# A change to a kernel

A Trainium2 kernel in raw Bass. Each change is traced through the code before it is run; then its result is given, and at the end why.

## The inputs

From the reference program:

~~~python
D_MODEL = 1024
BATCH = 1
SEQ = 1024
DEPTH = 1
N_MEM = 256
GDN_HEADS = 4
GDN_HEAD_DIM = 128
GDN_CONV = 4
GDN_CHUNK = 64
SWA_HEADS = 8
SWA_HEAD_DIM = 64
DILATED_BRANCHES = ((128, 1), (512, 4), (2048, 16))
SWA_BLOCK = 128
MEM_HEADS = 4
MEM_HEAD_DIM = D_MODEL // MEM_HEADS
D_FF = 2816
EPS = 1e-6
GDN_W = GDN_HEADS * GDN_HEAD_DIM
SWA_W = SWA_HEADS * SWA_HEAD_DIM
MIX_W = GDN_W + SWA_W
IN_SIZES = (GDN_W, GDN_W, GDN_W, GDN_W, GDN_HEADS, GDN_HEADS, SWA_W, SWA_W, SWA_W)
IN_COLS = sum(IN_SIZES)
IN_SPLITS = tuple(int(c) for c in np.cumsum(IN_SIZES)[:-1])
kernel_name = "hybrid_gdn_dilated_alibi_macaron_sandwich"
_drawn_inputs = setup_inputs
def setup_inputs(seed: int = 0) -> dict:
    key = jax.random.key(seed)
    ks = iter(jax.random.split(key, 40))
    nrm = lambda shape, fan_in: jax.random.normal(next(ks), shape, jnp.float32) * (fan_in ** -0.5)
    gain = lambda n: 1.0 + 0.05 * jax.random.normal(next(ks), (DEPTH, n), jnp.float32)
    x = jax.random.normal(next(ks), (BATCH, SEQ, D_MODEL), jnp.float32)
    mem = jax.random.normal(next(ks), (BATCH, N_MEM, D_MODEL), jnp.float32)
    a_log = jnp.log(jax.random.uniform(next(ks), (DEPTH, GDN_HEADS), jnp.float32, 1.0, 16.0))
    dt = jnp.exp(jax.random.uniform(next(ks), (DEPTH, GDN_HEADS), jnp.float32,
                                    np.log(1e-3), np.log(1e-1)))
    dt_bias = dt + jnp.log(-jnp.expm1(-dt))
    return {
        "x": x,
        "mem": mem,
        "ffn1_pre_g": gain(D_MODEL),
        "ffn1_w_gate": nrm((DEPTH, D_MODEL, D_FF), D_MODEL),
        "ffn1_w_up": nrm((DEPTH, D_MODEL, D_FF), D_MODEL),
        "ffn1_w_down": nrm((DEPTH, D_FF, D_MODEL), D_FF),
        "ffn1_post_g": gain(D_MODEL),
        "mix_pre_g": gain(D_MODEL),
        "w_in": nrm((DEPTH, D_MODEL, IN_COLS), D_MODEL),
        "gdn_conv_w": nrm((DEPTH, GDN_CONV, 3 * GDN_W), GDN_CONV),
        "gdn_a_log": a_log,
        "gdn_dt_bias": dt_bias,
        "gdn_norm_g": gain(GDN_HEAD_DIM),
        "w_out": nrm((DEPTH, MIX_W, D_MODEL), MIX_W),
        "mix_post_g": gain(D_MODEL),
        "mem_pre_g": gain(D_MODEL),
        "mem_kv_g": gain(D_MODEL),
        "mem_wq": nrm((DEPTH, D_MODEL, D_MODEL), D_MODEL),
        "mem_wk": nrm((DEPTH, D_MODEL, D_MODEL), D_MODEL),
        "mem_wv": nrm((DEPTH, D_MODEL, D_MODEL), D_MODEL),
        "mem_wo": nrm((DEPTH, D_MODEL, D_MODEL), D_MODEL),
        "mem_post_g": gain(D_MODEL),
        "ffn2_pre_g": gain(D_MODEL),
        "ffn2_w_gate": nrm((DEPTH, D_MODEL, D_FF), D_MODEL),
        "ffn2_w_up": nrm((DEPTH, D_MODEL, D_FF), D_MODEL),
        "ffn2_w_down": nrm((DEPTH, D_FF, D_MODEL), D_FF),
        "ffn2_post_g": gain(D_MODEL),
    }
def setup_inputs(seed=0):
    import zlib
    import numpy as np
    out = dict(_drawn_inputs(seed))
    spreads = {}
    factors = {'ffn2_pre_g': 2.937, 'ffn2_post_g': 4.208}
    for name, (base, spread) in spreads.items():
        noise = np.random.default_rng([zlib.crc32(name.encode()), seed]).standard_normal(out[name].shape)
        drawn = base * np.exp(spread * noise) if base else spread * noise
        out[name] = __import__('jax').numpy.asarray(drawn.astype(out[name].dtype))
    for name, factor in factors.items():
        out[name] = (out[name] * factor).astype(out[name].dtype)
    return out
~~~

## The kernel

This version passes the check below. Parts that the changes do not touch are left out, as marked.

~~~python
from contextlib import ExitStack
import math
import concourse.bass as bass
from concourse import mybir
F32 = mybir.dt.float32
F32R = mybir.dt.float32r
I32 = mybir.dt.int32
ACT = mybir.ActivationFunctionType
ALU = mybir.AluOpType
AXX = mybir.AxisListType.X
P = 128
D = 1024
# ... lines 13 to 15 left out
KT = D // P
TOK = 512
HALVES = S // TOK
TT = TOK // P
# ... lines 20 to 22 left out
EPS = 1e-6
GH, GD = 4, 128
AH, AD = 8, 64
GW = GH * GD
AB0 = 4 * GW
QB0 = AB0 + 2 * GH
LEVELS = (2, 4, 8, 16, 32, 64)
MH, MD = 4, 256
NEG = -1.0e30
FFN_STEPS = sum(CHUNKS) + len(CHUNKS) * (KT // 2)
GDN_STEPS = 2 * GW * 4 // (2 * P) // 2
ATT_STEPS = 3 * AH * AD // (2 * P)
MIX_STEPS = GDN_STEPS + 1 + ATT_STEPS + KT // 2
# ... lines 36 to 38 left out
MIX_0 = FFN1_0 + HALVES * FFN_STEPS
# ... lines 40 to 50 left out
def hybrid_layer(nc, t):
    ctx = ExitStack()
    with ctx:
        def sb(name, shape, dt=F32, scope=ctx):
            return scope.enter_context(nc.sbuf_tensor(name, shape, dt))
        def sem(name):
            return ctx.enter_context(nc.semaphore(name))
# ... lines 58 to 63 left out
        arena = sb("arena", [P, 16, 512])
        xn = arena[:, 0:8, :].rearrange("p (t c) n -> p t (c n)", t=TT)
        oT = arena[:, 8:16, :]
        ident = sb("ident", [P, P])
        ones = sb("ones", [P, P])
        tri_u = sb("tri_u", [P, P])
        tri_s = sb("tri_s", [P, P])
        m_lvl = sb("m_lvl", [P, 1 + len(LEVELS), P])
# ... lines 72 to 77 left out
        state = sb("state", [P, GH, GD])
# ... lines 79 to 83 left out
        half_pow = sb("half_pow", [P, 8])
        sm = sb("sm", [P, 24, 16])
# ... lines 86 to 91 left out
        cT, zT, kb0, vn0 = scoped([
            ("cT", [P, 12, TOK], F32), ("zT", [P, GH, TOK], F32),
# ... lines 94 to 97 left out
        kb1, vn1, qbT = cT[:, 0:4, :], cT[:, 4:8, :], cT[:, 8:12, :]
        kb = (kb0, kb1)
        vn = (vn0, vn1)
        def post_bufs(r):
            places = {1: (vn0[:, 0:2, :], vn0[:, 2:4, :], kb0[:, 0:2, :]),
                      2: (cT[:, 10:12, :], zT[:, 0:2, :], zT[:, 2:4, :]),
# ... lines 104 to 108 left out
            return arena[:, 0:8, :].rearrange("p a n -> p (a n)")[:, par * 2 * (TOK + 3):(par + 1) * 2 * (TOK + 3)].rearrange(
                "p (b n) -> p b n", b=2)
        def ptm(hd):
            return arena[:, 4 + 2 * (hd % 2):6 + 2 * (hd % 2), :]
        accp = [[ctx.enter_context(nc.psum_tensor(f"acc{a}{b}", [P, 512], F32)) for b in range(2)]
# ... lines 114 to 119 stand in the diff
            return [accp[0][0][:], accp[0][1][:]], accp[1][0][:], accp[1][1][:]
        LAST = ([FFN1_0 + (h + 1) * FFN_STEPS - 1 for h in range(HALVES)]
                + [MIX_0 + (h + 1) * MIX_STEPS - 1 for h in range(HALVES)]
                + [MEM_0 + (h + 1) * MEM_STEPS - 1 for h in range(HALVES)]
# ... lines 124 to 136 left out
        acc_free = sem("acc_free")
# ... lines 138 to 154 left out
        S_ = {n: sem(n) for n in (
            "ab_tr ab_sb ab_exp g_ok g_mm g_sb g_e g_be "
            "nat sq ssr v2 rs2 kq_n vb_ok em_x e_ok eb_ok kqt_tr kqt_sb kk a_ok t1 qk_ok u_tr u_sb "
            "as_ok lx lxs ly t_tr lu lt ks s_scl r_ok vnew vnew_sb o_mm st_ok o_ok o_sq o_ssr o_v o_rs on_ok "
            "on_tr mo_ok mx_hi mx_lo").split()}
# ... lines 160 to 165 left out
        def pairs_of(buf, s, second):
            return buf.rearrange("p (g t) -> p g t", t=2 * s)[:, :, s * second:s * second + s]
        def bc_h(v):
            return v.unsqueeze(2).to_broadcast([P, GH, P])
        def bc_m(m):
            return m.unsqueeze(1).to_broadcast([P, GH, P])
# ... lines 172 to 190 left out
        def _(sp):
            def load(p, par, blocks):
                if not isinstance(p, int) or p >= 2:
                    sp.wait_ge(w_lo_ok, p - 1)
                for dst, src in blocks:
                    sp.dma_start(dst, src).then_inc(w_landed[par], 16)
# ... lines 197 to 202 left out
            def ffn(p0, wg, wu, wd, before=None):
                f0 = 0
                for c, nf in enumerate(CHUNKS):
                    def up(p, j, par, f0=f0):
                        cs = slice((f0 + j) * P, (f0 + j + 1) * P) if isinstance(j, int) else bass.ds(j * P + f0 * P, P)
# ... lines 208 to 249 left out
        def _(pool):
# ... lines 251 to 278 left out
            def roots(ssq, rs, n0, n, own, own_n, done, scale=1.0 / D, eps=EPS):
                pool.tensor_scalar(rs[:, n0:n0 + n], ssq[:, n0:n0 + n], scale, eps, ALU.mult, ALU.add).then_inc(own, 1)
                pool.wait_ge(own, own_n)
                pool.tensor_tensor(rs[:, n0:n0 + n], rs[:, n0:n0 + n], half_pow[:, 0:n], ALU.pow).then_inc(done, 1)
# ... lines 283 to 285 left out
            def post(r):
# ... lines 287 to 289 left out
                elif r == 2:
                    pool.wait_ge(w_used, MIX_0 + MIX_STEPS - 3)
                elif r == 7:
                    pool.wait_ge(post_x, 7 * TT)
                name = ("ffn1_post_g", "mix_post_g", "mem_post_g", "ffn2_post_g")[r // 2]
                pool.dma_start(g_row, t[name][0].partition_broadcast(P)).then_inc(grow_in, 16)
                for k in range(TT):
                    n = r * TT + k
# ... lines 298 to 325 stand in the diff
                    pool.tensor_scalar(sm[:, 14, 0:4], sm[:, 14, 4:8], 1.0 / GD, EPS, ALU.mult, ALU.add).then_inc(S_["o_v"], 1)
                    pool.wait_ge(S_["o_v"], n + 1)
                    pool.tensor_tensor(sm[:, 14, 8:12], sm[:, 14, 0:4], half_pow[:, 0:4], ALU.pow).then_inc(S_["o_rs"], 1)
            def att(h):
# ... lines 330 to 332 left out
                for hd in range(AH):
# ... lines 334 to 342 left out
                    pool.tensor_scalar(bias, bias, 8.0 * 2.0 ** -(hd + 1), 0.0, ALU.mult, ALU.add).then_inc(B_["bias_i"], 1)
                    pool.wait_ge(B_["bias_i"], 3 * n + 2)
                    pool.wait_ge(B_["lm"], h + 1)
                    pool.tensor_tensor(bias, bias, arena[:, 12:14, :].rearrange("p a n -> p (a n)"), ALU.add).then_inc(B_["bias_i"], 1)
# ... lines 347 to 371 left out
        def _(pe):
# ... lines 373 to 378 left out
            def step(p, par, xh, xl, nk, n=TOK, blocks=2):
                pe.wait_ge(w_lo_ok, p + 1)
                if not isinstance(p, int) or p >= 2:
                    pe.wait_ge(acc_free, p - 1)
# ... lines 383 to 400 left out
            def post_tile(r, k):
                if k == 0:
                    pe.wait_ge(acc_free, LAST[r] + 1)
# ... lines 404 to 409 left out
            def first_down(p, nf, u0):
                par = p % 2
                pe.wait_ge(w_lo_ok, p + 1)
                pe.wait_ge(acc_free, p - 1)
# ... lines 414 to 448 left out
            def heads(buf):
                return buf.rearrange("p (h c) -> p h c", h=GH)
            def gdn(h):
                pe.wait_ge(acc_free, MIX_0 + h * MIX_STEPS + GDN_STEPS + 1)
                for l in range(TT):
                    last = pe.transpose(side[:, 0, l * 8:l * 8 + 8], arena[0:8, 15, l * P:(l + 1) * P], ident[0:8, 0:8])
                last.then_inc(S_["ab_tr"], 1)
                pe.wait_ge(S_["g_ok"], h + 1)
# ... lines 457 to 492 stand in the diff
                        m = 6 * n + v
                        pe.wait_ge(S_["as_ok"], m + 1)
                        if v:
                            pe.wait_ge(S_["lu"], m)
                        for hd in range(GH):
                            hs = slice(hd * P, (hd + 1) * P)
                            last = pe.matmul(pairs_of(side[:, 0, hs], s, 1), arena[:, 12 + v % 2, hs],
                                             pairs_of(arena[:, 10, hs], s, 1), start=True, stop=True)
                        last.then_inc(S_["lx"], 1)
                        if v:
                            for hd in range(GH):
                                hs = slice(hd * P, (hd + 1) * P)
                                last = pe.transpose(side[:, 2, hs], arena[:, 10, hs], ident[:])
                            last.then_inc(S_["t_tr"], 1)
                            pe.wait_ge(S_["lt"], 5 * n + v)
                        pe.wait_ge(S_["lxs"], m + 1)
# ... lines 509 to 541 stand in the diff
                    if l >= 2:
                        pe.wait_ge(B_["v_ok"], h * TT + l - 1)
                    else:
                        pe.wait_ge(S_["mo_ok"], (h + 1) * TT)
                    for b in range(4):
                        last = pe.transpose(side[:, l % 2, b * P:(b + 1) * P], arena[:, 8 + b, l * P:(l + 1) * P], ident[:])
# ... lines 548 to 550 left out
                def qk(u):
# ... lines 552 to 554 left out
                    rows = slice(64 * (hd % 2), 64 * (hd % 2) + 64)
# ... lines 556 to 563 left out
                def pv(u):
# ... lines 565 to 571 left out
                    for g in range(h + 1):
# ... lines 573 to 579 left out
                        if g == 0:
                            if u + 2 < len(units):
                                qk(u + 2)
                            if u >= 2:
                                pe.wait_ge(B_["o_ok"], n - 1)
# ... lines 585 to 593 left out
                pe.wait_ge(B_["o_ok"], (h + 1) * len(units))
# ... lines 595 to 602 left out
            def mem(h):
# ... lines 604 to 613 left out
                pe.wait_ge(acc_free, MEM_0 + h * MEM_STEPS + KT // 2)
# ... lines 615 to 645 left out
            for h in range(HALVES):
# ... lines 647 to 657 left out
                pe.wait_ge(acc_free, p + 1 + ATT_STEPS)
# ... lines 659 to 669 left out
            pe.wait_ge(acc_free, MEM_0)
# ... lines 671 to 697 left out
        def _(act):
# ... lines 699 to 706 left out
            def copy2(out, in_, s):
                act.activation(out, in_, ACT.Copy).then_inc(s, 1)
            def pre_a(q):
# ... lines 710 to 716 left out
                for k in range(nt):
                    src = memx[:, k, :] if q == 4 else x[:, (TT * (q % 2) if q < 4 else TT * ((q + 1) % 2)) + k, :]
                    if n0 + k:
                        act.wait_ge(pre_ssq, n0 + k)
                    act.activation(pre_junk, src, ACT.Square, accum_out=ssq_pre[:, n0 + k:n0 + k + 1]).then_inc(pre_ssq, 1)
# ... lines 722 to 729 left out
            def post_tile(r, k):
# ... lines 731 to 734 left out
                act.activation(post_bufs(r)[2], side[:, 2 * (k % 2):2 * (k % 2) + 2, :].rearrange("p a n -> p (a n)"),
                               ACT.Square, accum_out=ssq_post[:, n:n + 1]).then_inc(post_ssq, 1)
            def ffn(p0, r_prev, q_next):
                for c, nf in enumerate(CHUNKS):
                    def up(p, j, par):
                        prep(p + 1, 1 - par)
                        act.wait_ge(w_used, p + 1)
                        act.activation(sg[:, par, :], accp[par][0][:], ACT.Silu).then_inc(act_evac, 1)
                        act.wait_ge(acc_free, p + 1)
                        dst = act_hi[:, j, :] if isinstance(j, int) else act_hi[:, bass.ds(j, 1), :].rearrange("p a n -> p (a n)")
                        act.activation(dst, prod[:, par, :], ACT.Copy).then_inc(act_hi_ok, 1)
                    def down(p, j, par):
                        prep(p + 1, 1 - par)
                        if c == 0:
                            act.wait_ge(w_used, p + 1)
                            dst = oT[:, 2 * j, :] if isinstance(j, int) else oT[:, bass.ds(j * 2, 1), :].rearrange("p a n -> p (a n)")
                            act.activation(dst, accp[par][0][:], ACT.Copy).then_inc(act_evac, 1)
# ... lines 752 to 770 left out
            def plain(p0, n, dst, cols=TOK, r_prev=None, q_next=None):
                def body(p, j, par):
# ... lines 773 to 775 left out
                    act.activation(d, accp[par][0][:, 0:cols], ACT.Copy).then_inc(act_evac, 1)
# ... lines 777 to 785 left out
            def mix_in(h):
                p0 = MIX_0 + h * MIX_STEPS
                for j in range(6):
# ... lines 789 to 794 left out
                    act.activation(raw[:, 1, 3:3 + TOK], accp[par][1][:], ACT.Copy).then_inc(act_evac, 1)
                    act.wait_ge(conv_ok, n + 1)
                    act.activation(cT[:, 2 * j:2 * j + 2, :], yconv, ACT.Silu).then_inc(conv_silu, 1)
                    if j < TT:
                        post_tile(1 + h, j)
                for j in range(2):
# ... lines 801 to 804 left out
                    act.activation(zT[:, 2 * j, :], accp[par][0][:], ACT.Silu)
                    act.activation(zT[:, 2 * j + 1, :], accp[par][1][:], ACT.Silu).then_inc(act_evac, 1)
                p = p0 + GDN_STEPS
                prep(p + 1, 1 - p % 2)
                act.wait_ge(w_used, p + 1)
                act.activation(arena[0:8, 14, :], accp[p % 2][0][0:8, :], ACT.Copy).then_inc(act_evac, 1)
            def gdn(h):
                act.wait_ge(S_["ab_tr"], h + 1)
                act.activation(sm[:, 16:18, :].rearrange("p a n -> p (a n)"), side[:, 0, 0:32], ACT.Copy).then_inc(S_["ab_sb"], 1)
                act.wait_ge(S_["ab_exp"], 2 * h + 1)
                act.activation(sm[:, 3, :], sm[:, 3, :], ACT.Exp)
                act.activation(sm[:, 2, :], sm[:, 2, :], ACT.Exp).then_inc(S_["ab_exp"], 1)
                act.wait_ge(S_["g_e"], 2 * h + 1)
# ... lines 818 to 845 stand in the diff
                for l in range(TT):
                    act.wait_ge(B_["vt"], h * TT + l + 1)
                    copy2(vn[h][:, l, :], side[:, l % 2, :], B_["v_ok"])
                n_units = AH * TT
                def exp(u):
# ... lines 851 to 854 left out
                    act.activation(pb[:, 0:nk * P], pb[:, 0:nk * P], ACT.Exp, bias=sm[:, 19, n % 2:n % 2 + 1], scale=AD ** -0.5,
# ... lines 856 to 871 left out
            def mem(h):
# ... lines 873 to 879 left out
                for u in range(n_units):
# ... lines 881 to 887 left out
                    if i == TT - 1:
                        for d in range(2):
                            o = h * 8 + 2 * hd + d
                            act.wait_ge(M_["pv"], o + 1)
                            act.activation(h_hi[:, 2 * hd + d, :], accp[d][0][:], ACT.Copy).then_inc(M_["hi"], 1)
# ... lines 893 to 908 left out
            act.activation(neg_a[:], neg_a[:], ACT.Exp).then_inc(neg_rdy, 1)
# ... lines 910 to 939 left out
        def _(dve):
            n_seq = [0]
            def link(ins):
                n_seq[0] += 1
                ins.then_inc(dve_seq, 1)
                dve.wait_ge(dve_seq, n_seq[0])
            def prep(p, par):
# ... lines 947 to 949 left out
                dve.tensor_tensor(w_lo[:, par].rearrange("p b k n -> p (b k n)"),
                                  w_raw[:, par].rearrange("p b k n -> p (b k n)"),
                                  w_hi[:, par].bitcast(F32).rearrange("p b k n -> p (b k n)"),
                                  ALU.subtract).then_inc(w_lo_ok, 1)
            def lo_of(out, src, hi, s):
                dve.tensor_tensor(out, src, hi.bitcast(F32), ALU.subtract).then_inc(s, 1)
            def pre_a(q):
# ... lines 957 to 960 left out
                for k in range(nt):
                    src = memx[:, k, :] if q == 4 else x[:, (TT * (q % 2) if q < 4 else TT * ((q + 1) % 2)) + k, :]
                    dve.tensor_scalar(xn[:, k, :], src, rs_pre[:, n0 + k:n0 + k + 1], None, ALU.mult).then_inc(pre_xn, 1)
            def pre_k(q, k):
                w = PRE_TILES[q] * P
                dve.wait_ge(pre_hi, q * KT + k + 1)
                dve.scalar_tensor_tensor(out=h_lo[:, k, 0:w], in0=side[:, k % 2, 0:w], scalar=g_pre[:, PRE_GAIN[q], k:k + 1],
                                         in1=h_hi[:, k, 0:w].bitcast(F32), op0=ALU.mult, op1=ALU.subtract).then_inc(pre_lo, 1)
# ... lines 969 to 971 left out
            def post_tile(r, k):
# ... lines 973 to 981 left out
                dve.scalar_tensor_tensor(out=xt, in0=post_tmp, scalar=0.5 if r // 2 in (0, 3) else 1.0, in1=xt,
                                         op0=ALU.mult, op1=ALU.add).then_inc(post_x, 1)
            def ffn(p0, skip, h, u0, r_prev, q_next):
                for c, nf in enumerate(CHUNKS):
                    sk = ffn_skip(skip, h, c)
                    def up(p, j, par):
                        prep(p + 1, 1 - par)
                        dve.wait_ge(act_evac, p + (1 - sk))
                        dve.tensor_tensor(prod[:, par, :], accp[par][1][:], sg[:, par, :], ALU.mult).then_inc(acc_free, 1)
# ... lines 991 to 993 left out
                        dve.tensor_tensor(dst, prod[:, par, :], hi.bitcast(F32), ALU.subtract).then_inc(act_lo_ok, 1)
                    def down(p, j, par):
# ... lines 996 to 999 left out
                        if c == 0:
                            dve.wait_ge(act_evac, p + (1 - sk))
                            dve.tensor_copy(ot(1), accp[par][1][:]).then_inc(acc_free, 1)
                        else:
                            dve.tensor_tensor(ot(0), accp[par][0][:], ot(0), ALU.add)
                            dve.tensor_tensor(ot(1), accp[par][1][:], ot(1), ALU.add).then_inc(acc_free, 1)
# ... lines 1006 to 1026 left out
            def plain(p0, n, dst, cols=TOK, r_prev=None, q_next=None):
                def body(p, j, par):
# ... lines 1029 to 1031 left out
                    dve.tensor_copy(d, accp[par][1][:, 0:cols]).then_inc(acc_free, 1)
# ... lines 1033 to 1041 left out
            def mix_in(h):
                p0 = MIX_0 + h * MIX_STEPS
                for j in range(6):
# ... lines 1045 to 1053 left out
                    dve.tensor_copy(carry[:, ct, :], raw[:, :, TOK:TOK + 3]).then_inc(acc_free, 1)
                    dve.wait_ge(acc_free, p + 1)
# ... lines 1056 to 1070 left out
                for j in range(2):
# ... lines 1072 to 1074 left out
                    dve.tensor_scalar(zT[:, 2 * j:2 * j + 2, :], zT[:, 2 * j:2 * j + 2, :], ngain[:], None, ALU.mult).then_inc(acc_free, 1)
# ... lines 1076 to 1078 left out
                dve.tensor_copy(arena[0:8, 15, :], arena[0:8, 14, :]).then_inc(acc_free, 1)
            def hv(i):
                return arena[:, i, :].rearrange("p (h c) -> p h c", h=GH)
            def sv(b):
                return side[:, b, :].rearrange("p (h c) -> p h c", h=GH)
            def gdn(h):
# ... lines 1085 to 1088 left out
                g, be, eb, u = sm[:, 0, :], sm[:, 1, :], sm[:, 2, :], sm[:, 3, :]
# ... lines 1090 to 1095 left out
                link(dve.tensor_scalar(eb, eb, 1.0, None, ALU.add))
                link(dve.reciprocal(be, eb))
                link(dve.tensor_scalar(q, u, 2.0, None, ALU.add))
                link(dve.reciprocal(z2, q))
                link(dve.tensor_tensor(z, u, z2, ALU.mult))
                link(dve.tensor_tensor(z2, z, z, ALU.mult))
                link(dve.tensor_scalar(q, z2, 1.0 / 15, None, ALU.mult))
                for odd in (13, 11, 9, 7, 5, 3):
                    link(dve.scalar_tensor_tensor(out=q, in0=q, scalar=1.0 / odd, in1=z2, op0=ALU.add, op1=ALU.mult))
                link(dve.scalar_tensor_tensor(out=q, in0=q, scalar=1.0, in1=z, op0=ALU.add, op1=ALU.mult))
                link(dve.tensor_scalar(xx, xx, 0.0, None, ALU.max))
                link(dve.scalar_tensor_tensor(out=q, in0=q, scalar=2.0, in1=xx, op0=ALU.mult, op1=ALU.add))
                dve.wait_ge(neg_rdy, 1)
                link(dve.tensor_tensor(c4(q), c4(q), nab, ALU.mult))
                dve.tensor_scalar(g, q, -1.0, None, ALU.mult).then_inc(S_["g_ok"], 1)
                dve.wait_ge(S_["g_mm"], h + 1)
                link(dve.tensor_copy(sm[:, 7, :], side[:, 1, 0:16]))
                link(dve.tensor_copy(sm[:, 8, :], side[:, 2, 0:16]))
# ... lines 1114 to 1143 stand in the diff
                        u_s = pairs_of(arena[:, 10, :], s, 1)
                        dve.tensor_tensor(u_s, u_s, pairs_of(side[:, 1, :], s, 1), ALU.subtract).then_inc(S_["lu"], 1)
# ... lines 1146 to 1163 stand in the diff
                dd = arena[:, 0:2, :].rearrange("p a n -> p (a n)")
                m4 = arena[:, 2:4, :].rearrange("p a n -> p (a n)")
                m16 = arena[:, 4:6, :].rearrange("p a n -> p (a n)")
                lm = arena[:, 12:14, :].rearrange("p a n -> p (a n)")
                di = dd.bitcast(I32)
                ti = lm.bitcast(I32)
                if part == 1:
                    link(dve.scalar_tensor_tensor(out=m4, in0=di, scalar=0.0, in1=m4, op0=ALU.is_ge, op1=ALU.mult))
                    link(dve.tensor_scalar(lm, m4, 2.0, 8 * math.log(2.0), ALU.is_ge, ALU.mult))
                    link(dve.tensor_scalar(m16, m4, 3.0, 8 * math.log(1.5), ALU.is_ge, ALU.mult))
                    link(dve.tensor_tensor(lm, lm, m16, ALU.add))
                    link(dve.tensor_scalar(m4, m4, 1.0, NEG, ALU.is_lt, ALU.mult))
                    dve.tensor_tensor(lm, lm, m4, ALU.add).then_inc(B_["lm"], 1)
                    return
                dve.wait_ge(B_["di"], h + 1)
                link(dve.tensor_scalar(ti, di, 3, None, ALU.bitwise_and))
                link(dve.tensor_scalar(m4, ti, 0.0, None, ALU.is_equal))
                link(dve.tensor_scalar(ti, di, 15, None, ALU.bitwise_and))
                link(dve.tensor_scalar(m16, ti, 0.0, None, ALU.is_equal))
                link(dve.scalar_tensor_tensor(out=m4, in0=di, scalar=512.0, in1=m4, op0=ALU.is_le, op1=ALU.mult))
                link(dve.tensor_tensor(m4, m4, m16, ALU.add))
                link(dve.scalar_tensor_tensor(out=m4, in0=di, scalar=128.0, in1=m4, op0=ALU.is_le, op1=ALU.add))
            def att(h):
                n_units = AH * TT
                dve.wait_ge(S_["o_sq"], (h + 1) * TT)
# ... lines 1189 to 1213 left out
                def fin(u):
# ... lines 1215 to 1219 left out
                    dve.tensor_scalar(onat[:, i, hd * AD:(hd + 1) * AD], bank(n)[2][:, 0:AD], sm[:, 22, n % 4:n % 4 + 1],
                                      None, ALU.mult).then_inc(B_["o_ok"], 1)
# ... lines 1222 to 1304 left out
~~~

## The check

Each version is built for the chip and then run in the instruction-level simulator with its race detector on. The run must end, and the outputs must be finite and agree with the reference within bounds. A version can fail by a data race, a semaphore race, a deadlock, NaN or inf, wrong values, a read of memory that it has not written, or a refusal by the build. The simulator fills memory that was never written with NaN and refuses most reads of bytes that still belong to an earlier tile. The race detector takes semaphore waits and drains, with what follows from them, as order. Queue order serves between TensorE's matmuls and transposes, except in the row-tile case below; on another engine it does not order a compute instruction's write after an earlier compute instruction's read, whatever the distance. It also counts as data races, when nothing orders them, two engines on one PSUM bank and 32-partition quadrant, reads included; two matmuls from different row tiles of one tiling mode into one bank and quadrant; and two Pool instructions in which different Q7 cores both read or both write the same 16 partitions, the cores being counted from each operand's start partition. A wait on an engine's compute instruction covers its earlier compute instructions. Most reads of SBUF or PSUM bytes last written under another tensor's name are refused, padding included.

## Change 1, to the kernel above

~~~diff
--- before.py
+++ after.py
@@ -114,6 +114,19 @@
                 for a in range(2)]
         side = ctx.enter_context(nc.psum_tensor("side", [P, 4, 512], F32))
         pre_junk = side[:, 2:4, :].rearrange("p a n -> p (a n)")
+        def front_bank(b):
+            return accp[b // 2][b % 2]
+        def chunk_of(l, b):
+            return cT[:, b * GH:(b + 1) * GH, l * P:(l + 1) * P]
+        QN, KN, DECAY, T_, U_, AU = 0, 1, 4, 9, 10, 11
+        A_S = (12, 13)
+        R_, VNEW = 14, 15
+        def a_of(n):
+            return (5, 7)[n % 2]
+        def qk_of(n):
+            return (6, 8)[n % 2]
+        def kd_of(n):
+            return (3, 2)[n % 2]
         def bank(n):
             if n % 2:
                 return [side[:, 0, :], side[:, 1, :]], side[:, 2, :], side[:, 3, :]
@@ -298,28 +311,42 @@
                     pool.wait_ge(post_ssq, n + 1)
                     roots(ssq_post, rs_post, n, 1, post_v, n + 1, post_rs)
             def gdn(h):
+                def front(l, stage):
+                    n = h * TT + l
+                    E, Eb, Eu, kn, kd = (arena[:, i, :].rearrange("p (h c) -> p h c", h=GH)
+                                         for i in (DECAY, a_of(n), qk_of(n), KN, kd_of(n)))
+                    if stage == 1:
+                        pool.wait_ge(S_["ssr"], 2 * n + 2)
+                        pool.tensor_scalar(sm[:, 12, 0:4], sm[:, 10, 0:4], float(GD), EPS * GD, ALU.mult, ALU.add).then_inc(S_["v2"], 1)
+                        pool.tensor_scalar(sm[:, 12, 4:8], sm[:, 10, 4:8], 1.0, EPS, ALU.mult, ALU.add).then_inc(S_["v2"], 1)
+                        pool.wait_ge(S_["v2"], 2 * n + 2)
+                        pool.tensor_tensor(sm[:, 13, 0:8], sm[:, 12, 0:8], half_pow[:, 0:8], ALU.pow).then_inc(S_["rs2"], 1)
+                    elif stage == 3:
+                        pool.wait_ge(S_["e_ok"], n + 1)
+                        pool.tensor_tensor(Eb, E, bc_m(tri_s[:]), ALU.mult).then_inc(S_["eb_ok"], 1)
+                        pool.tensor_tensor(Eu, E, bc_m(tri_u[:]), ALU.mult).then_inc(S_["eb_ok"], 1)
+                        pool.wait_ge(S_["eb_ok"], 4 * n + 1)
+                        pool.tensor_tensor(Eb, Eb, bc_h(sm[:, 1, l * 4:l * 4 + 4]), ALU.mult).then_inc(S_["eb_ok"], 1)
+                    elif stage == 4:
+                        pool.wait_ge(S_["kq_n"], 2 * n + 2)
+                        pool.tensor_tensor(kd, kn, bc_h(sm[:, 6, l * 4:l * 4 + 4]), ALU.mult).then_inc(S_["eb_ok"], 1)
+                for stage in range(len(LEVELS)):
+                    front(0, stage)
                 for l in range(TT):
                     n = h * TT + l
-                    pool.wait_ge(S_["ssr"], 2 * n + 2)
-                    pool.tensor_scalar(sm[:, 12, 0:4], sm[:, 10, 0:4], float(GD), EPS * GD, ALU.mult, ALU.add).then_inc(S_["v2"], 1)
-                    pool.tensor_scalar(sm[:, 12, 4:8], sm[:, 10, 4:8], 1.0, EPS, ALU.mult, ALU.add).then_inc(S_["v2"], 1)
-                    pool.wait_ge(S_["v2"], 2 * n + 2)
-                    pool.tensor_tensor(sm[:, 13, 0:8], sm[:, 12, 0:8], half_pow[:, 0:8], ALU.pow).then_inc(S_["rs2"], 1)
-                    E, Eb, Eu, kn, kd = (arena[:, i, :].rearrange("p (h c) -> p h c", h=GH) for i in (4, 5, 6, 1, 3))
-                    pool.wait_ge(S_["e_ok"], n + 1)
-                    pool.tensor_tensor(Eb, E, bc_m(tri_s[:]), ALU.mult).then_inc(S_["eb_ok"], 1)
-                    pool.tensor_tensor(Eu, E, bc_m(tri_u[:]), ALU.mult).then_inc(S_["eb_ok"], 1)
-                    pool.wait_ge(S_["eb_ok"], 4 * n + 1)
-                    pool.tensor_tensor(Eb, Eb, bc_h(sm[:, 1, l * 4:l * 4 + 4]), ALU.mult).then_inc(S_["eb_ok"], 1)
-                    pool.wait_ge(S_["kq_n"], 2 * n + 2)
-                    pool.tensor_tensor(kd, kn, bc_h(sm[:, 6, l * 4:l * 4 + 4]), ALU.mult).then_inc(S_["eb_ok"], 1)
-                    A = arena[:, 5, :].rearrange("p (h c) -> p h c", h=GH)
+                    def block_of_a(v):
+                        pool.tensor_tensor(arena[:, A_S[v % 2], :].rearrange("p (h c) -> p h c", h=GH),
+                                           arena[:, a_of(n), :].rearrange("p (h c) -> p h c", h=GH),
+                                           bc_m(m_lvl[:, v + 1, :]), ALU.mult).then_inc(S_["as_ok"], 1)
                     pool.wait_ge(S_["a_ok"], n + 1)
+                    block_of_a(0)
+                    block_of_a(1)
                     for v in range(len(LEVELS)):
-                        if v >= 2:
-                            pool.wait_ge(S_["lx"], 6 * n + v - 1)
-                        pool.tensor_tensor(arena[:, 12 + v % 2, :].rearrange("p (h c) -> p h c", h=GH), A,
-                                           bc_m(m_lvl[:, v + 1, :]), ALU.mult).then_inc(S_["as_ok"], 1)
+                        if v + 2 < len(LEVELS):
+                            pool.wait_ge(S_["lx"], 6 * n + v + 1)
+                            block_of_a(v + 2)
+                        if l + 1 < TT:
+                            front(l + 1, v)
                     pool.wait_ge(S_["ks"], n + 1)
                     pool.tensor_tensor(state[:], state[:], bc_h(sm[:, 5, l * 4:l * 4 + 4]), ALU.mult).then_inc(S_["s_scl"], 1)
                     pool.wait_ge(S_["o_ssr"], n + 1)
@@ -457,36 +484,46 @@
                 pe.matmul(side[:, 1, 0:16], tri_u[:], sm[:, 0, :], start=True, stop=True)
                 pe.matmul(side[:, 2, 0:16], ones[:], sm[:, 0, :], start=True, stop=True).then_inc(S_["g_mm"], 1)
                 pe.wait_ge(S_["g_be"], h + 1)
+                def front(l, stage):
+                    n = h * TT + l
+                    if stage == 0:
+                        if l:
+                            pe.wait_ge(S_["qk_ok"], n)
+                        for b in range(3):
+                            for hd in range(GH):
+                                pe.transpose(front_bank(b)[:, hd * P:(hd + 1) * P], chunk_of(l, b)[:, hd, :], ident[:])
+                        pe.wait_ge(S_["g_sb"], n + 1)
+                        for hd in range(GH):
+                            last = pe.matmul(front_bank(3)[:, hd * P:(hd + 1) * P], arena[:, QN, hd * P:(hd + 1) * P], tri_u[:],
+                                             start=True, stop=True)
+                        last.then_inc(S_["nat"], 1)
+                    elif stage == 4:
+                        pe.wait_ge(S_["kq_n"], 2 * n + 2)
+                        for b, src in ((0, KN), (1, QN)):
+                            for hd in range(GH):
+                                last = pe.transpose(front_bank(b)[:, hd * P:(hd + 1) * P], arena[:, src, hd * P:(hd + 1) * P], ident[:])
+                        last.then_inc(S_["kqt_tr"], 1)
+                    elif stage == 5:
+                        pe.wait_ge(S_["kqt_sb"], 2 * n + 2)
+                        pe.wait_ge(S_["vb_ok"], n + 1)
+                        pe.wait_ge(S_["em_x"], n + 1)
+                        kT, qT = chunk_of(l, 1), chunk_of(l, 0)
+                        for hd in range(GH):
+                            hs = slice(hd * P, (hd + 1) * P)
+                            pe.matmul(front_bank(2)[:, hs], kT[:, hd, :], kT[:, hd, :], start=True, stop=True)
+                            last = pe.matmul(front_bank(3)[:, hs], kT[:, hd, :], qT[:, hd, :], start=True, stop=True)
+                        last.then_inc(S_["kk"], 1)
+                pe.wait_ge(acc_free, MIX_0 + h * MIX_STEPS + GDN_STEPS + 1)
+                for stage in range(len(LEVELS)):
+                    front(0, stage)
                 for l in range(TT):
                     n = h * TT + l
-                    cs = slice(l * P, (l + 1) * P)
-                    if n and l:
+                    if l:
                         pe.wait_ge(S_["mo_ok"], n)
-                    for b in range(3):
-                        for hd in range(GH):
-                            pe.transpose(side[:, b, hd * P:(hd + 1) * P], cT[:, b * GH + hd, cs], ident[:])
-                    pe.wait_ge(S_["g_sb"], n + 1)
-                    for hd in range(GH):
-                        last = pe.matmul(side[:, 3, hd * P:(hd + 1) * P], arena[:, 11, hd * P:(hd + 1) * P], tri_u[:],
-                                         start=True, stop=True)
-                    last.then_inc(S_["nat"], 1)
-                    pe.wait_ge(S_["kq_n"], 2 * n + 2)
-                    for b, src in ((0, 1), (1, 0)):
-                        for hd in range(GH):
-                            last = pe.transpose(side[:, b, hd * P:(hd + 1) * P], arena[:, src, hd * P:(hd + 1) * P], ident[:])
-                    last.then_inc(S_["kqt_tr"], 1)
-                    pe.wait_ge(S_["kqt_sb"], 2 * n + 2)
-                    pe.wait_ge(S_["vb_ok"], n + 1)
-                    pe.wait_ge(S_["em_x"], n + 1)
-                    for hd in range(GH):
-                        hs = slice(hd * P, (hd + 1) * P)
-                        pe.matmul(side[:, 2, hs], arena[:, 7, hs], arena[:, 7, hs], start=True, stop=True)
-                        last = pe.matmul(side[:, 3, hs], arena[:, 7, hs], arena[:, 8, hs], start=True, stop=True)
-                    last.then_inc(S_["kk"], 1)
                     pe.wait_ge(S_["t1"], n + 1)
                     for hd in range(GH):
                         hs = slice(hd * P, (hd + 1) * P)
-                        last = pe.transpose(side[:, 0, hs], arena[:, 9, hs], ident[:])
+                        last = pe.transpose(side[:, 0, hs], arena[:, T_, hs], ident[:])
                     last.then_inc(S_["u_tr"], 1)
                     pe.wait_ge(S_["u_sb"], n + 1)
                     for v, s in enumerate(LEVELS):
@@ -509,33 +546,35 @@
                         for hd in range(GH):
                             hs = slice(hd * P, (hd + 1) * P)
                             last = pe.matmul(pairs_of(side[:, 1, hs], s, 1), arena[:, 9, hs],
-                                             pairs_of(arena[:, 11, hs], s, 1), start=True, stop=True)
+                                             pairs_of(arena[:, AU, hs], s, 1), start=True, stop=True)
                         last.then_inc(S_["ly"], 1)
+                        if l + 1 < TT:
+                            front(l + 1, v)
                     pe.wait_ge(S_["lu"], 6 * n + 6)
                     pe.wait_ge(S_["qk_ok"], n + 1)
                     if n:
                         pe.wait_ge(S_["st_ok"], n)
                     for hd in range(GH):
                         hs = slice(hd * P, (hd + 1) * P)
-                        pe.matmul(side[:, 0, hs], arena[:, 7, hs], state[:, hd, :], start=True, stop=True)
-                        last = pe.matmul(side[:, 3, hs], arena[:, 8, hs], state[:, hd, :], start=True, stop=True)
+                        pe.matmul(side[:, 0, hs], chunk_of(l, 1)[:, hd, :], state[:, hd, :], start=True, stop=True)
+                        last = pe.matmul(side[:, 3, hs], chunk_of(l, 0)[:, hd, :], state[:, hd, :], start=True, stop=True)
                     last.then_inc(S_["ks"], 1)
                     pe.wait_ge(S_["r_ok"], n + 1)
                     for hd in range(GH):
                         hs = slice(hd * P, (hd + 1) * P)
-                        last = pe.matmul(side[:, 1, hs], arena[:, 10, hs], arena[:, 14, hs], start=True, stop=True)
+                        last = pe.matmul(side[:, 1, hs], arena[:, U_, hs], arena[:, R_, hs], start=True, stop=True)
                     last.then_inc(S_["vnew"], 1)
                     pe.wait_ge(S_["vnew_sb"], n + 1)
                     pe.wait_ge(S_["eb_ok"], 4 * n + 4)
                     for hd in range(GH):
                         hs = slice(hd * P, (hd + 1) * P)
-                        pe.matmul(side[:, 0, hs], arena[:, 3, hs], arena[:, 15, hs], start=True, stop=True)
-                        last = pe.matmul(side[:, 2, hs], arena[:, 6, hs], arena[:, 15, hs], start=True, stop=True)
+                        pe.matmul(side[:, 0, hs], arena[:, kd_of(n), hs], arena[:, VNEW, hs], start=True, stop=True)
+                        last = pe.matmul(side[:, 2, hs], arena[:, qk_of(n), hs], arena[:, VNEW, hs], start=True, stop=True)
                     last.then_inc(S_["o_mm"], 1)
                     pe.wait_ge(S_["on_ok"], n + 1)
                     for hd in range(GH):
                         hs = slice(hd * P, (hd + 1) * P)
-                        last = pe.transpose(side[:, 1, hs], arena[:, 2, hs], ident[:])
+                        last = pe.transpose(side[:, 1, hs], arena[:, R_, hs], ident[:])
                     last.then_inc(S_["on_tr"], 1)
             def att(h):
                 for l in range(TT):
@@ -818,28 +857,37 @@
                 act.activation(sm[:, 4, :], sm[:, 7, :], ACT.Exp)
                 act.activation(sm[:, 5, :], sm[:, 8, :], ACT.Exp)
                 act.activation(sm[:, 6, :], sm[:, 9, :], ACT.Exp).then_inc(S_["g_e"], 1)
+                def front(l, stage):
+                    n = h * TT + l
+                    if stage == 1:
+                        act.wait_ge(S_["nat"], n + 1)
+                        act.activation(arena[:, DECAY, :], front_bank(0)[:], ACT.Square).then_inc(S_["sq"], 1)
+                        act.activation(arena[:, a_of(n), :], front_bank(1)[:], ACT.Square).then_inc(S_["sq"], 1)
+                    elif stage == 2:
+                        act.wait_ge(S_["em_x"], n + 1)
+                        act.activation(arena[:, DECAY, :], arena[:, qk_of(n), :], ACT.Exp).then_inc(S_["e_ok"], 1)
+                    elif stage == 4:
+                        act.wait_ge(S_["kqt_tr"], n + 1)
+                        copy2(chunk_of(l, 1), front_bank(0)[:].rearrange("p (h c) -> p h c", h=GH), S_["kqt_sb"])
+                        copy2(chunk_of(l, 0), front_bank(1)[:].rearrange("p (h c) -> p h c", h=GH), S_["kqt_sb"])
+                for stage in range(len(LEVELS)):
+                    front(0, stage)
                 for l in range(TT):
                     n = h * TT + l
-                    act.wait_ge(S_["nat"], n + 1)
-                    act.activation(arena[:, 4, :], side[:, 0, :], ACT.Square).then_inc(S_["sq"], 1)
-                    act.activation(arena[:, 5, :], side[:, 1, :], ACT.Square).then_inc(S_["sq"], 1)
-                    act.wait_ge(S_["em_x"], n + 1)
-                    act.activation(arena[:, 4, :], arena[:, 12, :], ACT.Exp).then_inc(S_["e_ok"], 1)
-                    act.wait_ge(S_["kqt_tr"], n + 1)
-                    copy2(arena[:, 7, :], side[:, 0, :], S_["kqt_sb"])
-                    copy2(arena[:, 8, :], side[:, 1, :], S_["kqt_sb"])
                     act.wait_ge(S_["u_tr"], n + 1)
-                    copy2(arena[:, 10, :], side[:, 0, :], S_["u_sb"])
+                    copy2(arena[:, U_, :], side[:, 0, :], S_["u_sb"])
                     for v, s in enumerate(LEVELS):
                         m = 6 * n + v
                         act.wait_ge(S_["lx"], m + 1)
                         if v == 0 and n:
                             act.wait_ge(S_["ly"], m)
-                        copy2(pairs_of(arena[:, 11, :], s, 1), pairs_of(side[:, 0, :], s, 1), S_["lxs"])
+                        copy2(pairs_of(arena[:, AU, :], s, 1), pairs_of(side[:, 0, :], s, 1), S_["lxs"])
+                        if l + 1 < TT:
+                            front(l + 1, v)
                     act.wait_ge(S_["vnew"], n + 1)
-                    copy2(arena[:, 15, :], side[:, 1, :], S_["vnew_sb"])
+                    copy2(arena[:, VNEW, :], side[:, 1, :], S_["vnew_sb"])
                     act.wait_ge(S_["o_ok"], n + 1)
-                    act.activation(arena[:, 4, :], arena[:, 0, :], ACT.Square).then_inc(S_["o_sq"], 1)
+                    act.activation(arena[:, VNEW, :], arena[:, T_, :], ACT.Square).then_inc(S_["o_sq"], 1)
             def att(h):
                 act.wait_ge(S_["mo_ok"], (h + 1) * TT)
                 act.activation(h_hi[:, 0:4, :], zT[:], ACT.Copy).then_inc(S_["mx_hi"], 1)
@@ -1114,30 +1162,43 @@
                 dve.tensor_tensor(sm[:, 9, :], sm[:, 8, :], sm[:, 7, :], ALU.subtract).then_inc(S_["g_e"], 1)
                 dve.wait_ge(S_["g_e"], 2 * h + 2)
                 dve.tensor_tensor(sm[:, 15, :], sm[:, 4, :], be, ALU.mult).then_inc(S_["g_be"], 1)
+                def fv(b):
+                    return front_bank(b)[:].rearrange("p (h c) -> p h c", h=GH)
+                def front(l, stage):
+                    n = h * TT + l
+                    cs = slice(l * 4, l * 4 + 4)
+                    if stage == 0:
+                        dve.tensor_copy(hv(QN), bc_h(g[:, cs])).then_inc(S_["g_sb"], 1)
+                    elif stage == 1:
+                        dve.wait_ge(S_["sq"], 2 * n + 1)
+                        dve.tensor_reduce(sm[:, 10, 0:4], hv(DECAY), AXX, ALU.add).then_inc(S_["ssr"], 1)
+                        dve.wait_ge(S_["sq"], 2 * n + 2)
+                        dve.tensor_reduce(sm[:, 10, 4:8], hv(a_of(n)), AXX, ALU.add).then_inc(S_["ssr"], 1)
+                    elif stage == 2:
+                        ex = arena[:, qk_of(n), :]
+                        link(dve.tensor_tensor(hv(qk_of(n)), fv(3), bc_h(sm[:, 7, cs]), ALU.subtract))
+                        dve.scalar_tensor_tensor(out=ex, in0=ex, scalar=-1.0, in1=ex,
+                                                 op0=ALU.mult, op1=ALU.min).then_inc(S_["em_x"], 1)
+                        dve.tensor_tensor(chunk_of(l, 2), fv(2), bc_h(be[:, cs]), ALU.mult).then_inc(S_["vb_ok"], 1)
+                    elif stage == 3:
+                        dve.wait_ge(S_["rs2"], n + 1)
+                        dve.tensor_tensor(hv(QN), fv(0), bc_h(sm[:, 13, 0:4]), ALU.mult).then_inc(S_["kq_n"], 1)
+                        dve.tensor_tensor(hv(KN), fv(1), bc_h(sm[:, 13, 4:8]), ALU.mult).then_inc(S_["kq_n"], 1)
+                    elif stage == 5:
+                        dve.wait_ge(S_["kk"], n + 1)
+                        dve.wait_ge(S_["eb_ok"], 4 * n + 3)
+                        dve.tensor_tensor(hv(a_of(n)), fv(2), hv(a_of(n)), ALU.mult).then_inc(S_["a_ok"], 1)
+                        dve.tensor_tensor(hv(qk_of(n)), fv(3), hv(qk_of(n)), ALU.mult).then_inc(S_["qk_ok"], 1)
+                for stage in range(len(LEVELS)):
+                    front(0, stage)
                 for l in range(TT):
                     n = h * TT + l
                     cs = slice(l * 4, l * 4 + 4)
-                    if l:
-                        dve.wait_ge(S_["ly"], 6 * n)
-                    dve.tensor_copy(hv(11), bc_h(g[:, cs])).then_inc(S_["g_sb"], 1)
-                    dve.wait_ge(S_["sq"], 2 * n + 1)
-                    dve.tensor_reduce(sm[:, 10, 0:4], hv(4), AXX, ALU.add).then_inc(S_["ssr"], 1)
-                    dve.wait_ge(S_["sq"], 2 * n + 2)
-                    dve.tensor_reduce(sm[:, 10, 4:8], hv(5), AXX, ALU.add).then_inc(S_["ssr"], 1)
-                    link(dve.tensor_tensor(hv(12), sv(3), bc_h(sm[:, 7, cs]), ALU.subtract))
-                    dve.scalar_tensor_tensor(out=arena[:, 12, :], in0=arena[:, 12, :], scalar=-1.0, in1=arena[:, 12, :],
-                                             op0=ALU.mult, op1=ALU.min).then_inc(S_["em_x"], 1)
-                    dve.tensor_tensor(hv(2), sv(2), bc_h(be[:, cs]), ALU.mult).then_inc(S_["vb_ok"], 1)
-                    dve.wait_ge(S_["rs2"], n + 1)
-                    dve.tensor_tensor(hv(0), sv(0), bc_h(sm[:, 13, 0:4]), ALU.mult).then_inc(S_["kq_n"], 1)
-                    dve.tensor_tensor(hv(1), sv(1), bc_h(sm[:, 13, 4:8]), ALU.mult).then_inc(S_["kq_n"], 1)
-                    dve.wait_ge(S_["kk"], n + 1)
-                    dve.wait_ge(S_["eb_ok"], 4 * n + 3)
-                    dve.tensor_tensor(hv(5), sv(2), hv(5), ALU.mult).then_inc(S_["a_ok"], 1)
-                    dve.tensor_tensor(hv(6), sv(3), hv(6), ALU.mult).then_inc(S_["qk_ok"], 1)
                     dve.wait_ge(S_["a_ok"], n + 1)
-                    link(dve.tensor_tensor(hv(9), hv(5), bc_m(m_lvl[:, 0, :]), ALU.mult))
-                    dve.tensor_tensor(hv(9), bc_m(ident[:]), hv(9), ALU.subtract).then_inc(S_["t1"], 1)
+                    link(dve.tensor_tensor(hv(T_), hv(a_of(n)), bc_m(m_lvl[:, 0, :]), ALU.mult))
+                    dve.tensor_tensor(hv(T_), bc_m(ident[:]), hv(T_), ALU.subtract).then_inc(S_["t1"], 1)
+                    if l + 1 < TT:
+                        front(l + 1, 0)
                     for v, s in enumerate(LEVELS):
                         m = 6 * n + v
                         dve.wait_ge(S_["ly"], m + 1)
@@ -1146,18 +1207,20 @@
                         if v < len(LEVELS) - 1:
                             dve.wait_ge(S_["t_tr"], 5 * n + v + 1)
                             dve.tensor_copy(pairs_of(arena[:, 9, :], s, 0), pairs_of(side[:, 2, :], s, 0)).then_inc(S_["lt"], 1)
+                        if v and l + 1 < TT:
+                            front(l + 1, v)
                     dve.wait_ge(S_["ks"], n + 1)
-                    link(dve.tensor_tensor(hv(14), sv(0), bc_h(sm[:, 15, cs]), ALU.mult))
-                    dve.tensor_tensor(hv(14), hv(2), hv(14), ALU.subtract).then_inc(S_["r_ok"], 1)
-                    link(dve.tensor_tensor(hv(0), sv(3), bc_h(sm[:, 4, cs]), ALU.mult))
+                    link(dve.tensor_tensor(hv(R_), sv(0), bc_h(sm[:, 15, cs]), ALU.mult))
+                    dve.tensor_tensor(hv(R_), chunk_of(l, 2), hv(R_), ALU.subtract).then_inc(S_["r_ok"], 1)
+                    link(dve.tensor_tensor(hv(T_), sv(3), bc_h(sm[:, 4, cs]), ALU.mult))
                     dve.wait_ge(S_["o_mm"], n + 1)
                     dve.wait_ge(S_["s_scl"], n + 1)
                     dve.tensor_tensor(state[:], state[:], sv(0), ALU.add).then_inc(S_["st_ok"], 1)
-                    dve.tensor_tensor(hv(0), hv(0), sv(2), ALU.add).then_inc(S_["o_ok"], 1)
+                    dve.tensor_tensor(hv(T_), hv(T_), sv(2), ALU.add).then_inc(S_["o_ok"], 1)
                     dve.wait_ge(S_["o_sq"], n + 1)
-                    dve.tensor_reduce(sm[:, 14, 4:8], hv(4), AXX, ALU.add).then_inc(S_["o_ssr"], 1)
+                    dve.tensor_reduce(sm[:, 14, 4:8], hv(VNEW), AXX, ALU.add).then_inc(S_["o_ssr"], 1)
                     dve.wait_ge(S_["o_rs"], n + 1)
-                    dve.tensor_tensor(hv(2), hv(0), bc_h(sm[:, 14, 8:12]), ALU.mult).then_inc(S_["on_ok"], 1)
+                    dve.tensor_tensor(hv(R_), hv(T_), bc_h(sm[:, 14, 8:12]), ALU.mult).then_inc(S_["on_ok"], 1)
                     dve.wait_ge(S_["on_tr"], n + 1)
                     dve.tensor_tensor(zT[:, :, l * P:(l + 1) * P], sv(1), zT[:, :, l * P:(l + 1) * P], ALU.mult).then_inc(S_["mo_ok"], 1)
             def log_counts(h, part):
~~~

### Trace

1. Hunks in order.
 - Helpers: `front_bank` names the four `accp` banks, `chunk_of` a [P,4,128] window of `cT`. Arena slots: QN 0, KN 1, kd 3/2, DECAY 4, A 5/7, qk 6/8, T 9, U 10, AU 11, A_S 12/13, R 14, VNEW 15.
 - Pool: `front` stages 1, 3, 4 for chunk l+1 run inside chunk l's levels; `block_of_a` runs two ahead.
 - PE: `front` stages 0, 4, 5 on `accp`; q/k transposed are read from `cT`; kd, qk and on are moved.
 - ACT: stages 1, 2, 4; the o square goes to VNEW.
 - DVE: stages 0, 1, 2, 3, 5; o lives in T, on in R, v·beta in `chunk_of(l, 2)`.

2. Can the new interleaving deadlock? Chunk 0 (n=0) with chunk 1's front.
 - Pool passes `a_ok`≥1 and makes blocks 0 and 1. DVE issues `front(1,0)`, `g_sb`=2, before its levels.
 - PE v=0: lx, ly, then stage 0 waits `qk_ok`≥1 and `g_sb`≥2, both given; `nat`=2.
 - ACT v=1: lxs, then squares on `nat`≥2. DVE v=1 needs `t_tr`≥2 from PE v=2, which needs block 2 (Pool v=0, after `lx`≥1). DVE then reduces, `ssr`=4. Pool v=1 has issued block 3 before waiting for it.
 - DVE v=2 gives `em_x`=2 after lt, which needs PE v=3's t_tr, thus block 3, already issued. ACT v=2 gives `e_ok`=2; PE v=3 waits for ACT's lxs only after its t_tr.
 - Pool v=3 issues block 5, then stage 3. DVE v=3 needs `rs2`≥2 from Pool v=1 and gives `kq_n`=4; PE v=4 transposes on it; ACT v=4 copies; PE v=5 ends with `kk`=2; DVE v=5 needs `eb_ok`≥7, which Pool v=3 gave. No cycle. The last chunk skips the front, and the prologue runs stages in order on every engine.

3. Do counts match? `eb_ok`: three in stage 3, one in stage 4, so 4n+1, 4n+3, 4n+4 stand. `as_ok` still comes in order 0..5: block v+2 waits `lx` 6n+v+1, the reader of the slot it overwrites. `sq`, `ssr`, `v2`, `kq_n`, `kqt_sb` keep two per chunk, each from one engine. Waits are all thresholds, so running ahead only passes them.

4. Are the `accp` banks safe?
 - Prologue: `acc_free` ≥ MIX_0 + h·MIX_STEPS + GDN_STEPS + 1 follows DVE's last evacuation step. The DVE waits of the ab step are left out, but DVE copies arena 14, which ACT wrote from the bank.
 - Banks 0/1: ACT squares, then DVE reads after `sq` and `rs2`; PE overwrites after `kq_n`; ACT copies; PE has `kqt_sb` before kk.
 - Banks 2/3: DVE reads, PE waits `vb_ok` and `em_x`, writes kk, DVE reads, and the next stage 0 waits `qk_ok`≥n. The PSUM page forbids two engines on one bank and quadrant, reads included; ACT and DVE never meet on one here, since DVE's bank 0 read follows `sq` and ACT's copy follows PE's transposes. Closed.

5. Is `side` still ordered without the front? `u_tr` writes bank 0 after `t1`, and after `mo_ok`≥n for l>0. ks writes banks 0 and 3 after `lu` 6n+6; bank 3's previous reader, T := sv(3)·…, precedes `mo_ok`. vnew's bank 1 and o_mm's bank 2 follow lu and lt, and o_mm's bank 0 follows `r_ok`. At l=0, `g_be` covers the g reads. Nothing exposed.

6. QN and KN have one slot each: can chunk l+1 overwrite chunk l's too early? QN is rewritten in `front(l+1,0)`; its readers are PE's nat and transposes, before `kk`, which DVE waited for in stage 5. KN is rewritten in stage 3 after `rs2` n+2; Pool's kd product of chunk l precedes that increment in Pool's stream, so the wait covers it. PE's KN transposes are covered by `kk`.

7. DECAY: ACT squares over it after `nat` n+2, PE having waited `qk_ok` n+1, DVE having waited `eb_ok` 4n+3, hence both Pool reads of E. ACT's Exp waits `em_x`, later than DVE's reduction. Pool's Eu overwrites the exponent slot after `e_ok`, when ACT has read it.

8. Alternating slots at distance two, n=2 reusing n=0's.
 - A (5): Square in chunk 1 at v=1; Pool's last block of chunk 0 is behind `as_ok`≥6, PE's `lx`≥6, which ACT waited for. DVE's T read is behind `u_tr`.
 - qk (6): DVE writes in chunk 1 after its chunk 0 wait on `o_mm`.
 - kd (3): Pool waits `kq_n`≥6, issued by DVE after `o_mm`≥1.
 - A_S: blocks 0/1 wait `a_ok` n+1, behind `kk`, which follows the previous chunk's last lx on PE.

9. `sm` rows: 10 is rewritten after DVE's `rs2` wait of the earlier chunk; rows 12 and 13 after `ssr`, which DVE issued after `rs2` and `kq_n`. Pool's own write after read is thus closed by a wait.

10. `cT` windows are overwritten in place: who still reads? ACT writes windows 1 and 0 after `kqt_tr`, past PE's stage 0 transposes. DVE writes window 2 after `sq`, hence `nat`. All are F32 under cT's name, and each reader selects q=0, k=1 properly: transpose b=0 of KN goes to window 1. Chunk l+1's columns do not touch chunk l's. PE reads kT/qT after `kqt_sb`; DVE reads window 2 in r after `ks`, long past `vb_ok`. Later writers of `qbT`, `kb1`, `vn1` are projections; their placement is left out, yet old gdn already needed cT through its last chunk, and `w_used` behind PE's gdn stream covers `ks` and `r_ok`.

11. Tail moves. T is overwritten after `ly` 6n+6; ACT squares it after `o_ok` into VNEW, whose PE read ended by `o_mm`. DVE reduces VNEW on `o_sq`; the next VNEW copy waits `vnew`, behind a later `r_ok`. R takes on after `o_mm`; the next R write follows `on_tr`. The next T write also follows DVE's `on_tr` wait, so DVE's own read is closed.

12. After gdn, Pool and DVE reuse arena 0:8 and 12:14. Slots 0–8 and 12–13 have their last gdn reads before `o_mm`, earlier than `o_ssr` on Pool and `on_tr` on DVE. At entry, the many `link` waits and `g_mm` stand before DVE's early write of QN; ACT's older reads precede `ab_sb` and the evacuation. Pool touches no PSUM; no allocation grows.

13. No failure was found. The riskiest new access is the in-place `chunk_of` overwrite with late readers, closed by `act.wait_ge(S_["kqt_tr"], n + 1)` and the separate column windows. Left-out projection and att lines carry the remaining doubt. The forecast is a pass.

Verdict before the run: it passes the check (chance of passing: 86 in 100).

### Result

The version passed the check.

## Why change 1 passed

A near version deadlocked:

~~~text
DeadlockException: Deadlock detected!
simulate(): machine quiescent with 57 timeline(s) still parked — deadlock:
  core 0 I-12984: parked on SemWait { wait: SyncWait { sync_type: semaphore, id: 158, ant_name: Some("lx"), wait_mode: sem_ge_imm, wait_value: Some(2), wait_reg: None }, receive_overhead_ns: 8 }
  core 0 I-1546: parked on SemWait { wait: SyncWait { sync_type: semaphore, id: 158, ant_name: Some("lx"), wait_mode: sem_ge_imm, wait_value: Some(2), wait_reg: None }, receive_overhead_ns: 35 }
[cut]
~~~

From that version to this one:

~~~diff
--- before.py
+++ after.py
@@ -498,5 +498,5 @@
                                              start=True, stop=True)
                         last.then_inc(S_["nat"], 1)
-                    elif stage == 3:
+                    elif stage == 4:
                         pe.wait_ge(S_["kq_n"], 2 * n + 2)
                         for b, src in ((0, KN), (1, QN)):
@@ -504,5 +504,5 @@
                                 last = pe.transpose(front_bank(b)[:, hd * P:(hd + 1) * P], arena[:, src, hd * P:(hd + 1) * P], ident[:])
                         last.then_inc(S_["kqt_tr"], 1)
-                    elif stage == 4:
+                    elif stage == 5:
                         pe.wait_ge(S_["kqt_sb"], 2 * n + 2)
                         pe.wait_ge(S_["vb_ok"], n + 1)
@@ -867,5 +867,5 @@
                         act.wait_ge(S_["em_x"], n + 1)
                         act.activation(arena[:, DECAY, :], arena[:, qk_of(n), :], ACT.Exp).then_inc(S_["e_ok"], 1)
-                    elif stage == 3:
+                    elif stage == 4:
                         act.wait_ge(S_["kqt_tr"], n + 1)
                         copy2(chunk_of(l, 1), front_bank(0)[:].rearrange("p (h c) -> p h c", h=GH), S_["kqt_sb"])
@@ -1198,4 +1198,6 @@
                     link(dve.tensor_tensor(hv(T_), hv(a_of(n)), bc_m(m_lvl[:, 0, :]), ALU.mult))
                     dve.tensor_tensor(hv(T_), bc_m(ident[:]), hv(T_), ALU.subtract).then_inc(S_["t1"], 1)
+                    if l + 1 < TT:
+                        front(l + 1, 0)
                     for v, s in enumerate(LEVELS):
                         m = 6 * n + v
@@ -1206,5 +1208,5 @@
                             dve.wait_ge(S_["t_tr"], 5 * n + v + 1)
                             dve.tensor_copy(pairs_of(arena[:, 9, :], s, 0), pairs_of(side[:, 2, :], s, 0)).then_inc(S_["lt"], 1)
-                        if l + 1 < TT:
+                        if v and l + 1 < TT:
                             front(l + 1, v)
                     dve.wait_ge(S_["ks"], n + 1)
~~~

The place most easily broken is the interleaving of the next chunk's front with the current chunk's levels. DVE's level v, for v below 5, waits `t_tr` 5n+v+1, which PE raises only in its level v+1. A value that DVE issues after that wait cannot be needed by PE at the end of its level v. This rule comes from the code.

In the near version DVE issued `front(l+1, 0)` only after the v=0 wait on `t_tr`≥1. PE, after its first `ly`, ran stage 0 and waited `g_sb`≥2. PE never reached the second `lx`. The message fits: two instructions are parked on `lx`≥2, likely Pool's `pool.wait_ge(S_["lx"], 6 * n + v + 1)` at v=1 and ACT's `act.wait_ge(S_["lx"], m + 1)` at v=1.

The passing version calls `front(l + 1, 0)` right after `t1` and guards the later call with `if v and l + 1 < TT`.

PE's `kq_n` wait at stage 3 formed a second cycle, not run alone: DVE raises `kq_n`=4 after `t_tr`≥4, which comes from PE's v=4. It now stands at PE stage 4. ACT's `kqt_tr` stage and the `kk` stage move with it.

On a chip. No chip run of this version is shown, and a pass in the simulator leaves that open.

The trace in hindsight. Step 2 decided it: it ran chunk 0 with chunk 1's front and placed `g_sb`=2 before DVE's levels and `kq_n`=4 before PE's stage 4, the two spots the near version had wrong. One detail of step 10 is off: at h=1 ACT's `copy2(vn[h][:, l, :], side[:, l % 2, :], B_["v_ok"])` in `att` also writes `vn1`, behind `act.wait_ge(S_["mo_ok"], (h + 1) * TT)`, so its later writers are not only projections; the conclusion stands. The left-out evacuation waits behind step 4, the projection and att placement in step 10 and the entry and exit of gdn in step 12 rested on unseen lines; the pass settles these for the simulator only.

To carry over. When the next chunk's stages are interleaved into a loop in which one engine's iteration v waits on another's iteration v+1, check for each value that the waiting engine issues and the other needs at the end of an iteration that its producer issues it before that wait or that its consumer sits at least one iteration later.
